# A change to a kernel

A Trainium2 kernel in raw Bass. Each change is traced through the code before it is run; then its result is given, and at the end why.

## The inputs

From the reference program:

~~~python
D_MODEL = 1024
BATCH = 1
SEQ = 1024
DEPTH = 1
HEAD_DIM = 64
MIX_WIDTH = D_MODEL
A_WIDTH = MIX_WIDTH // 2
A_Q_HEADS = A_WIDTH // HEAD_DIM
A_KV_HEADS = A_Q_HEADS // 4
A_GROUP = A_Q_HEADS // A_KV_HEADS
A_KV_WIDTH = A_KV_HEADS * HEAD_DIM
WINDOW = 128
BLOCK = 128
SPAN = BLOCK + 2 * WINDOW
B_WIDTH = MIX_WIDTH - A_WIDTH
B_HEADS = B_WIDTH // (2 * HEAD_DIM)
B_VDIM = 2 * HEAD_DIM
ROPE_THETA = 10000.0
EPS = 1e-6
SCALE = 1.0 / math.sqrt(HEAD_DIM)
NEG = -1e30
IN_SIZES = (A_WIDTH, A_KV_WIDTH, A_KV_WIDTH, A_WIDTH, B_WIDTH, B_WIDTH, B_WIDTH, B_WIDTH)
IN_WIDTH = sum(IN_SIZES)
IN_SPLITS = tuple(int(v) for v in np.cumsum(IN_SIZES)[:-1])
kernel_name = "hymba_swa_sink_diffattn_adaln_encoder"
_drawn_inputs = setup_inputs
def setup_inputs(seed: int = 0) -> dict:
    key = jax.random.key(seed)
    ks = jax.random.split(key, 20)
    f32 = jnp.float32
    nrm = lambda k, shape, s: jax.random.normal(k, shape, f32) * s
    L = DEPTH
    return {
        "x": nrm(ks[0], (BATCH, SEQ, D_MODEL), 1.0),
        "c": nrm(ks[1], (BATCH, D_MODEL), 1.0),
        "positions": (jnp.arange(SEQ, dtype=jnp.int32)[None, :]
                      + jax.random.randint(ks[2], (BATCH, 1), 0, 4096, dtype=jnp.int32)),
        "w_ada": nrm(ks[3], (L, D_MODEL, 3 * D_MODEL), D_MODEL ** -0.5),
        "b_ada": nrm(ks[4], (L, 3 * D_MODEL), 0.02),
        "norm_gain": 1.0 + nrm(ks[5], (L, D_MODEL), 0.05),
        "w_in": nrm(ks[6], (L, D_MODEL, IN_WIDTH), D_MODEL ** -0.5),
        "q_norm_a": 1.0 + nrm(ks[7], (L, HEAD_DIM), 0.05),
        "k_norm_a": 1.0 + nrm(ks[8], (L, HEAD_DIM), 0.05),
        "sink_a": nrm(ks[9], (L, A_Q_HEADS), 0.5),
        "q_norm_b": 1.0 + nrm(ks[10], (L, HEAD_DIM), 0.05),
        "k_norm_b": 1.0 + nrm(ks[11], (L, HEAD_DIM), 0.05),
        "lambda_q1": nrm(ks[12], (L, HEAD_DIM), 0.1),
        "lambda_k1": nrm(ks[13], (L, HEAD_DIM), 0.1),
        "lambda_q2": nrm(ks[14], (L, HEAD_DIM), 0.1),
        "lambda_k2": nrm(ks[15], (L, HEAD_DIM), 0.1),
        "subln_gain": 1.0 + nrm(ks[16], (L, B_VDIM), 0.05),
        "w_out": nrm(ks[17], (L, MIX_WIDTH, D_MODEL), MIX_WIDTH ** -0.5),
    }
def setup_inputs(seed=0):
    import zlib
    import numpy as np
    out = dict(_drawn_inputs(seed))
    spreads = {}
    factors = {'b_ada': 3.169,
     'norm_gain': 3.053,
     'q_norm_a': 8.0,
     'k_norm_a': 8.0,
     'sink_a': 8.0,
     'q_norm_b': 8.0,
     'k_norm_b': 8.0,
     'lambda_q1': 8.0,
     'lambda_k1': 6.333,
     'lambda_q2': 64.0,
     'lambda_k2': 8.0,
     'subln_gain': 3.91}
    for name, (base, spread) in spreads.items():
        noise = np.random.default_rng([zlib.crc32(name.encode()), seed]).standard_normal(out[name].shape)
        drawn = base * np.exp(spread * noise) if base else spread * noise
        out[name] = __import__('jax').numpy.asarray(drawn.astype(out[name].dtype))
    for name, factor in factors.items():
        out[name] = (out[name] * factor).astype(out[name].dtype)
    return out
~~~

## The kernel

This version passes the check below. Parts that the changes do not touch are left out, as marked.

~~~python
import numpy as np
from contextlib import ExitStack
import concourse.bass as bass
from concourse import mybir
F32 = mybir.dt.float32
F32R = mybir.dt.float32r
I32 = mybir.dt.int32
ACT = mybir.ActivationFunctionType
ALU = mybir.AluOpType
AXX = mybir.AxisListType.X
P = 128
S = 1024
D = 1024
HD = 64
NT = S // P
NK = D // P
CW = 512
HB = 4
HA = 8
GA = 2
NFULL = 6
NPROJ = (NFULL + 1) * NT
EPS = 1e-6
LAMBDA_INIT = 0.2
ROPE_THETA = 10000.0
MAGIC = 1.5 * 2.0 ** 23
PI_IN = 3.1415925
MASKED = -2.0 ** 100
def columns(parts):
    at, out = 0, {}
    for name, n in parts:
        out[name] = (at, at + n)
        at += n
    return out, at
PARAMS, N_PARAMS = columns((("gain", 4 * HD), ("gain_swapped", 4 * HD), ("sink", HA), ("subln", 2 * HD),
                            ("lambdas", 4 * HD), ("c", NK), ("b_shift", NK), ("b_scale", NK),
                            ("norm_gain", NK)))
CONSTS, N_CONSTS = columns((("identity", P), ("halves", HD), ("ones", P), ("band", 3 * P), ("inv_freq", HD // 2),
                            ("gain_scale", 4 * HD), ("swap_scale", 4 * HD)))
def two_pi_parts():
    rest, parts = 2 * np.pi, []
    for _ in range(3):
        step = 2.0 ** (np.floor(np.log2(rest)) - 8)
        parts.append(float(np.floor(rest / step) * step))
        rest -= parts[-1]
    return parts + [float(np.float32(rest))]
def hymba_kernel(nc, x, w_ada, w_in, w_kv, w_out, params, positions, b_gate, consts, out, debug=None):
    gates_dram = nc.dram_tensor("gates_dram", [S, D], F32, kind="Internal").ap()
    mem = ExitStack()
    def sb(name, shape, dt=F32):
        return mem.enter_context(nc.sbuf_tensor(name, shape, dt))
    def sem(name):
        return mem.enter_context(nc.semaphore(name))
    def phase_tensors(makers):
        with ExitStack() as scope:
            return [scope.enter_context(nc.sbuf_tensor(n, s, d)) for n, s, d in makers]
    with mem:
# ... lines 58 to 65 left out
        def const(name):
            return cst[:, CONSTS[name][0]:CONSTS[name][1]]
        def param(name):
            return par[:, PARAMS[name][0]:PARAMS[name][1]]
        first = [("qk_b", [P, 2, NT, CW], F32), ("v_b", [P, NT, CW], F32)]
        (qk_b, v_b, h_hi, h_lo, w_hi, w_lo, w_raw, sq, rot, cos_sin, tab, stat) = phase_tensors(first + [
            ("h_hi", [P, NK, S], F32R), ("h_lo", [P, NK, S], F32R),
            ("w_hi", [P, NK, CW], F32R), ("w_lo", [P, NK, CW], F32R),
            ("w_raw", [P, 4, CW], F32), ("sq", [P, 2, CW], F32), ("rot", [P, 2, CW], F32),
            ("cos_sin", [P, 2, NT, HD // 2], F32), ("tab", [P, 2, NT, HD], F32),
            ("stat", [P, 4, NT, HA], F32)])
        _, mod_acc, x_in, x_sq = phase_tensors([("hold_qkv", [P, 3, NT, CW], F32), ("mod_acc", [P, 2 * D], F32),
                                                ("x_in", [P, 4, D], F32), ("x_sq", [P, D], F32)])
# ... lines 79 to 101 left out
        ps = [mem.enter_context(nc.psum_tensor(f"ps{i}", [P, 2, 512], F32)) for i in range(4)]
        acc = [ps[i // 2][:, i % 2, :] for i in range(4)]
        silu_c, scale_a, shift_b = small[:, 0:8], small[:, 8:16], small[:, 16:24]
# ... lines 105 to 111 left out
        x_t = [v_b[:, :, :].rearrange("p t c -> p (t c)").rearrange("p (k s) -> p k s", k=NK // 2),
               q_a[:, :, :].rearrange("p t c -> p (t c)").rearrange("p (k s) -> p k s", k=NK // 2)]
# ... lines 114 to 122 left out
        x_recip, x_normed, x_turned, x_kept = sem("x_recip"), sem("x_normed"), sem("x_turned"), sem("x_kept")
        setup_dve, setup_act, trig_step = sem("setup_dve"), sem("setup_act"), sem("trig_step")
        mod_cols, mod_done = sem("mod_cols"), sem("mod_done")
        h_affine, h_split, h_ready = sem("h_affine"), sem("h_split"), sem("h_ready")
# ... lines 127 to 162 left out
        groups = ((0, 1), (1, 4), (4, 8))
# ... lines 164 to 166 left out
        def heads(ap, n):
            return ap.rearrange("p (h d) -> p h d", h=n)
        def wait_apart(name, engine, semaphore, value):
            engine.wait_ge(semaphore, value)
            if not isinstance(value, int):
                engine.sem_inc(carrier[name], 1)
        STEP0 = 6
        def steps(engine, step, after_exponentials):
            for s in range(STEP0):
                step(0, s, True)
            with engine.Fori(0, HB - 1) as h:
                for s in range(STEP0, STEP0 + NT):
                    step(h, s, True)
            for s in range(STEP0, STEP0 + NT):
                step(HB - 1, s, s < NT)
                if s == NT:
                    after_exponentials()
        def tile_steps(engine, step):
            def both(i0):
                for parity in range(2):
                    for s in range(4):
                        step(i0 + parity, parity, s)
# ... lines 189 to 196 left out
        def token_steps(engine, step):
            def both(pair):
                for parity in range(2):
                    step(pair, parity)
            both(0)
            with engine.Fori(1, NT // 2 - 1) as pair:
                both(pair)
            both(NT // 2 - 1)
        def exists(i):
            return not isinstance(i, int) or 0 <= i < NT
        def n_keys(i):
            return 2 if isinstance(i, int) and i in (0, NT - 1) else 3
        def pair_before(i, s):
            return (i, s - 1) if s else (i - 1, 3)
        def head_q(h):
            return qk_b[:, 0, :, bass.ds(h * P, P)].rearrange("p t (c d) -> p t c d", c=2)
        def head_k(h):
            return qk_b[:, 1, :, bass.ds(h * P, P)].rearrange("p t (c d) -> p t c d", c=2)
        block = mem.enter_context(nc.Block())
        @block.sync
        def _(sp):
# ... lines 218 to 222 left out
            for k in range(NK):
# ... lines 224 to 231 left out
                else:
                    sp.wait_ge(x_turned, k - 3)
                    sp.dma_start(x_in[:, k % 4, :], x[k * P:(k + 1) * P, :]).then_inc(x_loaded[k % 4], 16)
            with sp.Fori(0, NFULL - 1) as ci:
# ... lines 236 to 251 left out
            def gates_load(t, parity):
                sp.dma_start(gates[:, parity, :], gates_dram[bass.ds(t * P, P), :]).then_inc(gates_in[parity], 16)
            def x_load(t, parity):
                sp.dma_start(x_res[:, parity, :], x[bass.ds(t * P, P), :]).then_inc(x_in_again[parity], 16)
# ... lines 256 to 263 left out
            def token(pair, parity):
                t = 2 * pair + parity
                if exists(t + 2):
                    sp.wait_ge(c_cat, 2 * t + 2)
                    gates_load(t + 2, parity)
                sp.wait_ge(c_out, t + 1)
                sp.dma_start(out[bass.ds(t * P, P), :], o_out[:, parity, :]).then_inc(stored[parity], 16)
                if exists(t + 2):
                    x_load(t + 2, parity)
# ... lines 273 to 276 left out
        def _(pool):
            def rope(place, n_heads, t, m):
                n = n_heads * HD
                v = place.rearrange("p (h e d) -> p h e d", h=n_heads, e=2)
# ... lines 281 to 289 left out
                wait_apart("pool", pool, rot_step, 3 * m + 3)
                pool.tensor_tensor(place, sq[:, t % 2, 0:n], rot[:, t % 2, 0:n], ALU.add).then_inc(rope_done, 1)
            def tables(g, m0):
                wait_apart("pool", pool, rope_done, ROPE0 + m0)
                gain = heads(param("gain"), 4)[:, bass.ds(g, 1), :].rearrange("p o (e d) -> p o e d", e=2)
                swap = heads(param("gain_swapped"), 4)[:, bass.ds(g, 1), :].rearrange("p o (e d) -> p o e d", e=2)
                for i, w in enumerate((gain, swap)):
                    for e in range(2):
                        dst = tab[:, i, :, :].rearrange("p t (e d) -> p t e d", e=2)[:, :, e, :]
                        pool.tensor_tensor(dst, cos_sin[:, i, :, :],
                                           w[:, :, e, :].broadcast_to([P, NT, HD // 2]),
                                           ALU.mult).then_inc(table_done, 1)
            def norm_chunk(ci, g, place, n_heads):
                tables(g, g * NT)
                wait_apart("pool", pool, table_done, 4 * g + 4)
                for t in range(NT):
                    wait_apart("pool", pool, bank_free[t % 4], 2 * ci + t // 4 + 1 + BANK0)
                    rope(place(t), n_heads, t, g * NT + t)
# ... lines 308 to 330 left out
            def hi(dst, src, done):
                one = ones
                while len(one.shape) < len(src.shape):
                    one = one.unsqueeze(1)
                pool.tensor_tensor(dst, src, one.broadcast_to(list(src.shape)), ALU.mult).then_inc(done, 1)
            def lo(dst, src, high, done):
                pool.tensor_tensor(dst, src, high.bitcast(F32), ALU.subtract).then_inc(done, 1)
            def stage_high(h, c):
                if c == 0:
                    wait_apart("pool", pool, b_set, 6 * h)
                hi(q_st[:, :, c, 0, :], head_q(h)[:, :, c, :], b_stage)
                hi(q_st[:, :, c, 2, :], head_q(h)[:, :, c, :], b_stage)
                hi(k_st[:, :, c, 0, :], head_k(h)[:, :, c, :], b_stage)
            def stage_low(h):
                wait_apart("pool", pool, b_stage, 10 * h - 4)
                for c in range(2):
                    lo(q_st[:, :, c, 1, :], head_q(h)[:, :, c, :], q_st[:, :, c, 0, :], b_stage)
                    lo(k_st[:, :, c, 1, :], head_k(h)[:, :, c, :], k_st[:, :, c, 0, :], b_stage)
            def stage_v(h, half):
                r = slice(4 * half, 4 * half + 4)
                v = v_b[:, r, bass.ds(h * P, P)]
                hi(v_hi[:, r, :], v, b_v)
                wait_apart("pool", pool, b_v, 4 * h + 2 * half + 1)
                lo(v_lo[:, r, :], v, v_hi[:, r, :], b_v)
            def combine(h, s):
                wait_apart("pool", pool, b_small, 2 * (NT * h + s) + 2)
                pool.tensor_tensor(prob[:, 0, 1, :], prob[:, 0, 1, :],
                                   bst[:, 6, s % NT:s % NT + 1].broadcast_to([P, S]), ALU.mult
                                   ).then_inc(b_scaled, 1)
                wait_apart("pool", pool, b_scaled, 4 * h + s // 2 + 1)
                pool.tensor_tensor(prob[:, 0, 0, :], prob[:, 0, 0, :], prob[:, 0, 1, :], ALU.add
                                   ).then_inc(b_attn[0], 1)
# ... lines 363 to 394 left out
            def stage_qa(i):
                if i >= 1:
                    pool.wait_ge(a_qset, 4 * i)
                else:
                    pool.wait_ge(b_set, 6 * HB)
                q = heads(q_a[:, i, :], HA)
                hi(qa_st[:, :, 0, :], q, a_qst)
                hi(qa_st[:, :, 2, :], q, a_qst)
                pool.wait_ge(a_qst, 3 * i + 1)
                lo(qa_st[:, :, 1, :], q, qa_st[:, :, 0, :], a_qst)
            def stage_va(i, g):
                if i >= 1:
                    pool.wait_ge(a_pv, 2 * i - 1 + g)
                k0 = max(i - 1, 0)
                v = kv_a[:, k0:k0 + n_keys(i), 2 * HD + g * HD:2 * HD + (g + 1) * HD]
                hi(va_st[:, 0:n_keys(i), g, 0, :], v, a_vst)
                pool.wait_ge(a_vst, 4 * i + 2 * g + 1)
                lo(va_st[:, 0:n_keys(i), g, 1, :], v, va_st[:, 0:n_keys(i), g, 0, :], a_vst)
            def split_wo(k):
                pool.wait_ge(wo_in[k % 2], 16 * (k // 2 + 1))
                hi(wo_hi[:, k, :], wo_raw[:, k % 2, :], wo_split)
                pool.wait_ge(wo_split, 2 * k + 1)
                lo(wo_lo[:, k, :], wo_raw[:, k % 2, :], wo_hi[:, k, :], wo_split)
# ... lines 418 to 422 left out
            def squares(t):
                if t >= 2:
                    pool.wait_ge(c_ssq, t - 1)
                yb = heads(y_b[:, t, :], HB)
                pool.tensor_tensor(y_sq[:, t % 2, :, :], yb, yb, ALU.mult).then_inc(c_sq, 1)
# ... lines 428 to 439 left out
            def gain(t):
                wait_apart("pool", pool, c_norm, t + 1)
                yb = y_b[:, bass.ds(t, 1), :].rearrange("p o (h d) -> p (o h) d", h=HB)
                pool.tensor_tensor(yb, yb, param("subln").unsqueeze(1).broadcast_to([P, HB, 2 * HD]), ALU.mult
                                   ).then_inc(c_gain, 1)
            def gated(t, pair, parity):
                wait_apart("pool", pool, gates_in[parity], 16 * pair + 16)
                if exists(t - 2):
                    wait_apart("pool", pool, c_turn, t - 1)
                pool.tensor_tensor(y_cat[:, parity, 0:CW], q_a[:, bass.ds(t, 1), :].rearrange("p o c -> p (o c)"),
                                   gates[:, parity, 0:CW], ALU.mult).then_inc(c_cat, 1)
                wait_apart("pool", pool, c_gain, t + 1)
                pool.tensor_tensor(y_cat[:, parity, CW:D], y_b[:, bass.ds(t, 1), :].rearrange("p o c -> p (o c)"),
                                   gates[:, parity, CW:D], ALU.mult).then_inc(c_cat, 1)
            def token(pair, parity):
                t = 2 * pair + parity
                if exists(t + 2):
                    gain(t + 2)
                    gated(t + 2, pair + 1, parity)
                wait_apart("pool", pool, c_scaled, t + 1)
                wait_apart("pool", pool, x_in_again[parity], 16 * pair + 16)
                pool.tensor_tensor(o_out[:, parity, :], o_out[:, parity, :], x_res[:, parity, :], ALU.add
                                   ).then_inc(c_out, 1)
            for t in range(2):
                gain(t)
            pool.wait_ge(a_pv, 2 * NT)
            for t in range(2):
                gated(t, 0, t)
            token_steps(pool, token)
        @block.scalar
        def _(act):
            act.wait_ge(load, 48)
            act.activation(silu_c, param("c"), ACT.Silu).then_inc(setup_act, 1)
            def split_w(k):
                act.wait_ge(w_loaded[k % 4], 16 * (k // 4 + 1))
                act.activation(w_hi[:, k, :], w_raw[:, k % 4, :], ACT.Copy).then_inc(w_hi_done, 1)
            def square(k):
                act.wait_ge(x_loaded[k % 4], 16 * (k // 4 + 1))
                act.activation(x_sq[:, :], x_in[:, k % 4, :], ACT.Square, accum_out=x_ssq[:, k:k + 1]
                               ).then_inc(x_squared, 1)
            square(0)
            for k in range(NK):
                if k < 4:
                    split_w(k)
                act.wait_ge(x_mean, k + 1)
                act.activation(x_std[:, k:k + 1], x_ms[:, k:k + 1], ACT.Sqrt).then_inc(x_root, 1)
                if k + 1 < NK:
                    square(k + 1)
                act.wait_ge(x_turned, k + 1)
                for half in range(2):
                    act.activation(x_t[half][:, :, k * P:(k + 1) * P], ps[2 + k % 2][:, half, :].rearrange(
                        "p (k s) -> p k s", k=4), ACT.Copy).then_inc(x_kept, 1)
            for k in range(4, NK):
                split_w(k)
            act.wait_ge(mod_done, 2)
            act.wait_ge(x_kept, 2 * NK)
            for a, b in groups:
                for k in range(NK):
                    place = x_t[k // 4][:, k % 4, a * P:b * P]
                    act.activation(place, place, ACT.Identity, bias=shift_b[:, k:k + 1],
                                   scale=scale_a[:, k:k + 1]).then_inc(h_affine, 1)
            act.wait_ge(setup_dve, 4)
            act.activation(cos_sin[:, 0, :, :].rearrange("p t d -> p (t d)"), ang_c, ACT.Sin).then_inc(setup_act, 1)
            act.activation(cos_sin[:, 1, :, :].rearrange("p t d -> p (t d)"), ang_r, ACT.Sin).then_inc(setup_act, 1)
            act.wait_ge(setup_act, 3)
            def refill(ci, n):
                for k in range(NK):
                    if k < NK - 1:
                        act.wait_ge(w_slot_free, (NK - 1) * ci + k + 1)
                    else:
                        act.wait_ge(proj_done, NT * ci + NT)
                    act.wait_ge(w_loaded[k % 4], 32 * ci + 16 * (k // 4) + 48)
                    act.activation(w_hi[:, k, 0:n], w_raw[:, k % 4, 0:n], ACT.Copy).then_inc(w_hi_done, 1)
            def norm_tile(ci, t, m, n):
                act.wait_ge(proj_done, NT * ci + t + 1)
                act.wait_ge(rope_done, m + t + 1)
                act.activation(sq[:, t % 2, 0:n], acc[t % 4][:, 0:n], ACT.Square).then_inc(squared, 1)
                act.wait_ge(ssq_done, 2 * (m + t) + 2)
                act.activation(stat[:, 2, t, 0:n // HD], stat[:, 1, t, 0:n // HD], ACT.Sqrt).then_inc(std_done, 1)
            def copy_tile(ci, t):
                act.wait_ge(proj_done, NT * ci + t + 1)
                act.activation(v_b[:, t, :], acc[t % 4], ACT.Copy).then_inc(bank_free[t % 4], 1)
            def gate_tile(ci, t):
                act.wait_ge(proj_done, NT * ci + t + 1)
                act.wait_ge(gate_stored[t % 2], (ci - 3) * (16 * NT // 2) + 16 * (t // 2) + 16)
                act.activation(sq[:, t % 2, :], acc[t % 4], ACT.Silu).then_inc(bank_free[t % 4], 1)
                act.wait_ge(bank_free[t % 4], 2 * ci + t // 4 + 1 + BANK0)
                act.dma_start(gates_dram[t * P:(t + 1) * P, bass.ds((ci - 3) * CW, CW)], sq[:, t % 2, :]
                              ).then_inc(gate_stored[t % 2], 16)
# ... lines 529 to 554 left out
            act.wait_ge(proj_done, NPROJ)
            for place, src in ((0, 0), (2, 0)):
                act.activation(q_st[:, :, :, place, :], head_q(0), ACT.Copy).then_inc(b_first_hi, 1)
                if place == 0:
                    act.activation(k_st[:, :, :, 0, :], head_k(0), ACT.Copy).then_inc(b_first_hi, 1)
            def set_copy(h, n):
                act.wait_ge(b_set, 6 * h + n + 1)
                act.activation((q1t, q2t, kt)[n % 3][:, n // 3, :],
                               ps[n % 2][:, :, :].rearrange("p a c -> p (a c)"), ACT.Copy).then_inc(b_set_act, 1)
            for n in (0, 2, 4):
                set_copy(0, n)
            def o_copy(h, s, new):
                if s % 2 == 1 and s >= 5 and (new or s < NT + 5):
                    m = (s - 5) // 2
                    act.wait_ge(b_pv, 4 * h + m + 1)
                    act.activation(o_tb[:, m % 2, :], ps[3][:, 0, (m % 2) * 2 * P:(m % 2 + 1) * 2 * P], ACT.Copy
                                   ).then_inc(b_ot, 1)
            def step(h, s, new):
                g = NT * h + s
                if s >= 2 and (new or s < NT + 2):
                    act.wait_ge(b_turn, g - 1)
                    act.activation(at_hi[:, :, (s - 2) // 2 % 2, (s % 2) * P:(s % 2 + 1) * P],
                                   ps[2][:, :, :].rearrange("p a (k s) -> p (a k) s", k=4), ACT.Copy
                                   ).then_inc(b_hi, 1)
                if not new:
                    o_copy(h, s, new)
                    return
                for c in range(2):
                    act.wait_ge(b_max, 2 * g + c + 1)
                    act.activation(prob[:, s % 2, c, :], ps[c][:, :, :].rearrange("p a c -> p (a c)"), ACT.Exp,
                                   bias=bst[:, c, s % NT:s % NT + 1],
                                   accum_out=bst[:, 2 + c, s % NT:s % NT + 1]).then_inc(b_exp, 1)
                if s == NT - 1 and not (isinstance(h, int) and h == HB - 1):
# ... lines 588 to 590 left out
            def keys_a():
                act.wait_ge(a_kset, 1)
                act.activation(kta[:, 0, :], ps[0][:, :, :].rearrange("p a c -> p (a c)"), ACT.Copy
                               ).then_inc(a_kt_act, 1)
            steps(act, step, keys_a)
            def q_copy(i, parity, half):
                act.wait_ge(a_qset, 4 * i + 2 * half + 1)
                act.activation(qa1[:, parity, 4 * half:4 * half + 4, :].rearrange("p h s -> p (h s)"),
                               ps[3][:, 1, :], ACT.Copy).then_inc(a_qt_act, 1)
            def step_a(i, parity, s):
                n = 4 * i + s
                bi, bs = pair_before(i, s)
                if exists(bi):
                    nk = n_keys(bi)
                    act.wait_ge(a_turn, n)
                    act.activation(pt_hi[:, bs // 2, 0:nk, (bs % 2) * 2 * P:(bs % 2 + 1) * 2 * P].rearrange(
                        "p k (h s) -> p h k s", h=2), ps[2][:, :, 0:nk * P].rearrange("p h (k s) -> p h k s", k=nk),
                        ACT.Copy).then_inc(a_hi, 1)
                if exists(i):
                    nk = n_keys(i)
# ... lines 611 to 615 left out
                if s % 2 == 0 and exists(i - 1):
                    act.wait_ge(a_pv, 2 * i - 1 + s // 2)
                    act.activation(o_ta[:, 1 - parity, s // 2, :], ps[3][:, 0, :], ACT.Copy).then_inc(a_ot, 1)
                if s in (1, 2) and exists(i) and exists(i + 1):
                    q_copy(i + 1, 1 - parity, s - 1)
# ... lines 621 to 625 left out
            def root(t0, t1, n):
                act.wait_ge(c_mean, n)
                act.activation(y_stat[:, 2, t0:t1, :], y_stat[:, 1, t0:t1, :], ACT.Sqrt).then_inc(c_std, 1)
# ... lines 629 to 631 left out
            def y_hi(t, parity):
                act.wait_ge(c_turn, t + 1)
                act.activation(yt_hi[:, parity, :, :].rearrange("p k s -> p (k s)"),
                               ps[2][:, :, :].rearrange("p a c -> p (a c)"), ACT.Copy).then_inc(c_hi, 1)
            def token(pair, parity):
                t = 2 * pair + parity
                if exists(t + 1):
                    y_hi(t + 1, 1 - parity)
# ... lines 640 to 643 left out
        def _(dve):
            dve.memset(ones, 1.0).then_inc(setup_dve, 1)
            dve.memset(gate_row[:, :], 0.0).then_inc(gate_zero, 1)
            dve.wait_ge(load, 48)
            dve.tensor_tensor(param("gain"), param("gain"), const("gain_scale"), ALU.mult).then_inc(setup_dve, 1)
            dve.tensor_tensor(param("gain_swapped"), param("gain_swapped"), const("swap_scale"), ALU.mult
                              ).then_inc(setup_dve, 1)
            n_trig = [0]
            def link(instruction):
                n_trig[0] += 1
                instruction.then_inc(trig_step, 1)
                dve.wait_ge(trig_step, n_trig[0])
            link(dve.tensor_copy(ident_r[:, :], const("identity")))
            link(dve.tensor_copy(pos_f, pos_i))
            link(dve.tensor_tensor(ang.rearrange("p (t d) -> p t d", t=NT),
                                   pos_f.unsqueeze(2).broadcast_to([P, NT, HD // 2]),
                                   const("inv_freq").unsqueeze(1).broadcast_to([P, NT, HD // 2]), ALU.mult))
            def whole_turns(turn):
                link(dve.tensor_scalar(ang_n, ang, 1.0 / (2 * np.pi), turn, ALU.mult, ALU.add))
                link(dve.tensor_scalar(ang_n, ang_n, MAGIC, MAGIC, ALU.add, ALU.subtract))
            def less_turns(place, which):
                for n in which:
                    link(dve.scalar_tensor_tensor(place, ang_n, -two_pi_parts()[n], ang if n == 0 else place,
                                                  ALU.mult, ALU.add))
            def bounded(place, turn):
                link(dve.tensor_scalar(place, place, turn * 2 * np.pi, PI_IN, ALU.add, ALU.min))
                link(dve.tensor_scalar(place, place, -PI_IN, None, ALU.max))
            def angles(k):
                place, turn = (ang_r, 0.0) if k < 4 else (ang_c, 0.25)
                if k % 4 == 0:
                    whole_turns(turn)
                elif k % 4 < 3:
                    less_turns(place, (2 * (k % 4) - 2, 2 * (k % 4) - 1))
                else:
                    bounded(place, turn)
                if k == NK - 1:
                    dve.tensor_copy(small[:, 80:81], ones).then_inc(setup_dve, 1)
            def low_w(k):
                dve.wait_ge(w_hi_done, k + 1)
                dve.tensor_tensor(w_lo[:, k, :], w_raw[:, k % 4, :], w_hi[:, k, :].bitcast(F32), ALU.subtract
                                  ).then_inc(w_ready, 1)
            acc2 = mod_acc[:, :]
            def sum_ada(k):
                dve.wait_ge(ada_in[k % 4], 16 * (k // 4 + 1))
                if k == 0:
                    dve.wait_ge(setup_act, 1)
                    dve.tensor_scalar(acc2, ada[:, 0, :], silu_c[:, 0:1], None, ALU.mult).then_inc(ada_sum, 1)
                else:
                    dve.wait_ge(ada_sum, k)
                    dve.scalar_tensor_tensor(acc2, ada[:, k % 4, :], silu_c[:, k:k + 1], acc2, ALU.mult, ALU.add
                                             ).then_inc(ada_sum, 1)
            for k in range(NK):
                if 2 * k < NK:
                    sum_ada(2 * k)
                dve.wait_ge(x_squared, k + 1)
                dve.tensor_scalar(x_ms[:, k:k + 1], x_ssq[:, k:k + 1], 1.0 / D, EPS, ALU.mult, ALU.add
                                  ).then_inc(x_mean, 1)
                if k < 4:
                    low_w(k)
                angles(k)
                dve.wait_ge(x_root, k + 1)
                dve.reciprocal(x_rstd[:, k:k + 1], x_std[:, k:k + 1]).then_inc(x_recip, 1)
                dve.wait_ge(x_recip, k + 1)
                dve.tensor_scalar(x_in[:, k % 4, :], x_in[:, k % 4, :], x_rstd[:, k:k + 1], None, ALU.mult
                                  ).then_inc(x_normed, 1)
                if 2 * k < NK:
                    sum_ada(2 * k + 1)
            for k in range(4, NK):
                low_w(k)
            dve.wait_ge(mod_cols, 1)
            dve.tensor_tensor(shift_b, ps[0][:, 0, 0:8], param("b_shift"), ALU.add).then_inc(mod_done, 1)
            link(dve.tensor_tensor(scale_a, ps[0][:, 0, 8:16], param("b_scale"), ALU.add))
            dve.scalar_tensor_tensor(scale_a, scale_a, 1.0, param("norm_gain"), ALU.add, ALU.mult
                                     ).then_inc(mod_done, 1)
            for n, (a, b) in enumerate(groups):
                for half in range(2):
                    dve.wait_ge(h_affine, NK * n + 4 * half + 4)
                    dve.tensor_copy(h_hi[:, 4 * half:4 * half + 4, a * P:b * P], x_t[half][:, :, a * P:b * P]
                                    ).then_inc(h_split, 1)
                for half in range(2):
                    dve.wait_ge(h_split, 2 * n + half + 1)
                    low = dve.tensor_tensor(h_lo[:, 4 * half:4 * half + 4, a * P:b * P],
                                            x_t[half][:, :, a * P:b * P],
                                            h_hi[:, 4 * half:4 * half + 4, a * P:b * P].bitcast(F32), ALU.subtract)
                low.then_inc(h_ready, 1)
            def refill(ci, n):
                for k in range(NK):
                    dve.wait_ge(w_hi_done, NK * ci + k + NK + 1)
                    dve.tensor_tensor(w_lo[:, k, 0:n], w_raw[:, k % 4, 0:n], w_hi[:, k, 0:n].bitcast(F32),
                                      ALU.subtract).then_inc(w_ready, 1)
            def norm_tile(ci, t, m, place, n):
                nh = n // HD
                dve.wait_ge(squared, m + t + 1)
                dve.tensor_reduce(stat[:, 0, t, 0:nh], heads(sq[:, t % 2, 0:n], nh), AXX, ALU.add
                                  ).then_inc(ssq_done, 1)
                dve.wait_ge(ssq_done, 2 * (m + t) + 1)
                dve.tensor_scalar(stat[:, 1, t, 0:nh], stat[:, 0, t, 0:nh], 1.0 / HD, EPS, ALU.mult, ALU.add
                                  ).then_inc(ssq_done, 1)
                dve.wait_ge(std_done, m + t + 1)
                dve.reciprocal(stat[:, 3, t, 0:nh], stat[:, 2, t, 0:nh]).then_inc(rstd_done, 1)
                dve.wait_ge(rstd_done, m + t + 1)
                if n < CW:
                    dve.tensor_copy(kv_a[:, t, 2 * HD:4 * HD], acc[t % 4][:, 2 * HD:4 * HD])
                dve.tensor_tensor(heads(place, nh), heads(acc[t % 4][:, 0:n], nh),
                                  stat[:, 3, t, 0:nh].unsqueeze(2).broadcast_to([P, nh, HD]), ALU.mult
                                  ).then_inc(bank_free[t % 4], 1)
            def norm_chunk(ci, m, place, n, next_n):
                for t in range(NT - 1):
                    norm_tile(ci, t, m, place(t), n)
                if next_n:
                    refill(ci, next_n)
                norm_tile(ci, NT - 1, m, place(NT - 1), n)
            with dve.Fori(0, 2) as ci:
                norm_chunk(ci, ci * NT, lambda t: qk_b[:, bass.ds(ci, 1), t, :].rearrange("p o c -> p (o c)"),
                           CW, CW)
            for k in range(NK):
                dve.wait_ge(gate_loaded[k % 4], 16 * (k // 4 + 1))
                dve.wait_ge(gate_sum, k) if k else dve.wait_ge(gate_bias, 16)
                dve.scalar_tensor_tensor(gate_row[:, :], gate_in[:, k % 4, :], silu_c[:, k:k + 1],
                                         gate_row[:, :], ALU.mult, ALU.add).then_inc(gate_sum, 1)
            lam = param("lambdas").rearrange("p (a b d) -> p a b d", a=2, b=2)
            link(dve.tensor_tensor(lam[:, :, 0, :], lam[:, :, 0, :], lam[:, :, 1, :], ALU.mult))
            dve.tensor_reduce(lam_sum, lam[:, :, 0, :], AXX, ALU.add).then_inc(setup_dve, 1)
            dve.tensor_scalar(param("subln"), param("subln"), 1.0 - LAMBDA_INIT, None, ALU.mult
                              ).then_inc(setup_dve, 1)
            refill(2, CW)
# ... lines 770 to 775 left out
            dve.wait_ge(setup_act, 4)
            link(dve.tensor_scalar(neg_sink, param("sink"), -1.0, None, ALU.mult))
            link(dve.tensor_scalar(neg_lam, lam_exp[:, 1:2], lam_exp[:, 0:1], -LAMBDA_INIT, ALU.subtract, ALU.add))
            for n, (st, src) in enumerate(((q_st, head_q(0)), (k_st, head_k(0)))):
                dve.wait_ge(b_first_hi, n + 1)
                dve.tensor_tensor(st[:, :, :, 1, :], src, st[:, :, :, 0, :].bitcast(F32), ALU.subtract
                                  ).then_inc(b_first_lo, 1)
            def set_copy(h, n):
                dve.wait_ge(b_set, 6 * h + n + 1)
                dve.tensor_copy((q1t, q2t, kt)[n % 3][:, n // 3, :],
                                ps[n % 2][:, :, :].rearrange("p a c -> p (a c)")).then_inc(b_set_dve, 1)
            for n in (1, 3, 5):
                set_copy(0, n)
            def write_y(h, s):
                if s % 2 == 1 and s >= 7:
                    m = (s - 7) // 2
                    dve.wait_ge(b_back, 4 * h + m + 1)
                    dve.tensor_tensor(y_b[:, 2 * (m % 4):2 * (m % 4) + 2, bass.ds((h + m // 4) * P, P)],
                                      ps[3][:, 1, (m % 2) * 2 * P:(m % 2 + 1) * 2 * P].rearrange(
                                          "p (t d) -> p t d", t=2),
                                      bst[:, 4, 2 * (m % 4):2 * (m % 4) + 2].unsqueeze(2).broadcast_to([P, 2, P]),
                                      ALU.mult).then_inc(b_y, 1)
            def step(h, s, new):
# ... lines 799 to 805 left out
                if s >= 2 and (new or s < NT + 2):
                    dve.wait_ge(b_hi, g - 1)
                    place = slice((s % 2) * P, (s % 2 + 1) * P)
                    dve.tensor_tensor(at_lo[:, :, (s - 2) // 2 % 2, place],
                                      ps[2][:, :, :].rearrange("p a (k s) -> p (a k) s", k=4),
                                      at_hi[:, :, (s - 2) // 2 % 2, place].bitcast(F32), ALU.subtract
                                      ).then_inc(b_lo, 1)
                write_y(h, s)
# ... lines 814 to 823 left out
                if s % 2 == 1:
                    dve.wait_ge(b_small, 2 * g + 2)
                    dve.scalar_tensor_tensor(prob[:, 1, 0, :], prob[:, 1, 1, :], bst[:, 6, j:j + 1],
                                             prob[:, 1, 0, :], ALU.mult, ALU.add).then_inc(b_attn[1], 1)
            def keys_a():
                dve.wait_ge(a_kset, 2)
                dve.tensor_copy(kta[:, 1, :], ps[1][:, :, :].rearrange("p a c -> p (a c)")).then_inc(a_kt_dve, 1)
            steps(dve, step, keys_a)
            def q_copy(i, parity, half):
                dve.wait_ge(a_qset, 4 * i + 2 * half + 2)
                dve.tensor_copy(qa2[:, parity, 4 * half:4 * half + 4, :].rearrange("p h s -> p (h s)"),
                                ps[3][:, 1, :]).then_inc(a_qt_dve, 1)
            def step_a(i, parity, s):
# ... lines 837 to 847 left out
                if s == 3 and exists(i):
                    dve.wait_ge(a_neg, n + 1)
                    dve.tensor_tensor(ast[:, parity, 3, :], ast[:, parity, 1, :], param("sink"), ALU.add
                                      ).then_inc(a_sink, 1)
                if s == 1 and exists(i - 2):
# ... lines 853 to 858 left out
                if exists(bi):
                    nk = n_keys(bi)
                    place = pt_hi[:, bs // 2, 0:nk, (bs % 2) * 2 * P:(bs % 2 + 1) * 2 * P]
                    low = pt_lo[:, bs // 2, 0:nk, (bs % 2) * 2 * P:(bs % 2 + 1) * 2 * P]
                    dve.wait_ge(a_hi, n)
                    dve.tensor_tensor(low.rearrange("p k (h s) -> p h k s", h=2),
                                      ps[2][:, :, 0:nk * P].rearrange("p h (k s) -> p h k s", k=nk),
                                      place.rearrange("p k (h s) -> p h k s", h=2).bitcast(F32), ALU.subtract
                                      ).then_inc(a_lo, 1)
                if s == 0 and exists(i - 1):
                    dve.wait_ge(a_sink_exp, i)
                    dve.tensor_tensor(ast[:, 1 - parity, 5, :], ast[:, 1 - parity, 4, :], ast[:, 1 - parity, 2, :],
                                      ALU.add).then_inc(a_den, 1)
                    dve.wait_ge(a_den, 2 * i - 1)
                    dve.reciprocal(ast[:, 1 - parity, 6, :], ast[:, 1 - parity, 5, :]).then_inc(a_den, 1)
# ... lines 874 to 884 left out
            def sums(t, parity):
                dve.wait_ge(c_sq, t + 1)
                dve.tensor_reduce(y_stat[:, 0, bass.ds(t, 1), :].rearrange("p o h -> p (o h)"),
                                  y_sq[:, parity, :, :], AXX, ALU.add).then_inc(c_ssq, 1)
            def means(t0, t1, n):
                dve.wait_ge(c_ssq, t1)
                dve.tensor_scalar(y_stat[:, 1, t0:t1, :], y_stat[:, 0, t0:t1, :], 1.0 / (2 * HD), EPS,
                                  ALU.mult, ALU.add).then_inc(c_mean, 1)
            def reciprocals(t0, t1, n):
                dve.wait_ge(c_std, n)
                dve.reciprocal(y_stat[:, 3, t0:t1, :], y_stat[:, 2, t0:t1, :]).then_inc(c_rstd, 1)
                dve.wait_ge(c_rstd, n)
            def normed(t):
                yb = y_b[:, bass.ds(t, 1), :].rearrange("p o (h d) -> p (o h) d", h=HB)
                rstd = y_stat[:, 3, bass.ds(t, 1), :].rearrange("p o h -> p (o h)")
                dve.tensor_tensor(yb, yb, rstd.unsqueeze(2).broadcast_to([P, HB, 2 * HD]), ALU.mult
                                  ).then_inc(c_norm, 1)
# ... lines 902 to 907 left out
            def y_low(t, parity):
                dve.wait_ge(c_hi, t + 1)
                dve.tensor_tensor(yt_lo[:, parity, :, :].rearrange("p k s -> p (k s)"),
                                  ps[2][:, :, :].rearrange("p a c -> p (a c)"),
                                  yt_hi[:, parity, :, :].rearrange("p k s -> p (k s)").bitcast(F32), ALU.subtract
                                  ).then_inc(c_lo, 1)
            def token(pair, parity):
                t = 2 * pair + parity
                if exists(t + 2):
                    normed(t + 2)
                if exists(t + 1):
                    y_low(t + 1, 1 - parity)
                dve.wait_ge(c_mm, t + 1)
                if exists(t - 2):
                    dve.wait_ge(stored[parity], 16 * pair)
                dve.tensor_tensor(o_out[:, parity, :], ps[parity][:, :, :].rearrange("p a c -> p (a c)"),
                                  gate_row[:, :], ALU.mult).then_inc(c_scaled, 1)
            reciprocals(NT - 2, NT, 2)
            y_low(0, 0)
            token_steps(dve, token)
        @block.tensor
        def _(pe):
            ident = const("identity")
            pe.wait_ge(load, 48)
            pe.wait_ge(setup_dve, 3)
            def turn_x(t):
                pe.wait_ge(x_normed, t + 1)
                if t >= 2:
                    pe.wait_ge(x_kept, 2 * (t - 1))
                for k in range(NK):
                    last = pe.transpose(ps[2 + t % 2][:, k // 4, (k % 4) * P:(k % 4 + 1) * P],
                                        x_in[:, t % 4, k * P:(k + 1) * P], ident)
                last.then_inc(x_turned, 1)
            for t in range(5):
                turn_x(t)
            pe.wait_ge(ada_sum, NK)
            for j in range(16):
                last = pe.matmul(ps[0][:, 0, j:j + 1], mod_acc[:, j * P:(j + 1) * P], ones, start=True, stop=True)
            last.then_inc(mod_cols, 1)
            for t in range(5, NT):
                turn_x(t)
            pe.wait_ge(mod_done, 2)
            def proj_chunk(ci, n):
                for t in range(NT):
                    pe.wait_ge(bank_free[t % 4], 2 * ci + t // 4 + BANK0)
                    if t in (0, 1, 4):
                        pe.wait_ge(h_ready, (0, 1, 4).index(t) + 1)
                    tok = slice(t * P, (t + 1) * P)
                    for k in range(NK):
                        if t == 0:
                            pe.wait_ge(w_ready, NK * ci + k + 1)
                        pe.matmul(acc[t % 4][:, 0:n], h_hi[:, k, tok], w_hi[:, k, 0:n], start=(k == 0), stop=False)
                        pe.matmul(acc[t % 4][:, 0:n], h_hi[:, k, tok], w_lo[:, k, 0:n], start=False, stop=False)
                        last = pe.matmul(acc[t % 4][:, 0:n], h_lo[:, k, tok], w_hi[:, k, 0:n], start=False,
                                         stop=(k == NK - 1))
                        if t == NT - 1 and k < NK - 1:
                            last.then_inc(w_slot_free, 1)
                    last.then_inc(proj_done, 1)
            with pe.Fori(0, NFULL) as ci:
                proj_chunk(ci, CW)
            pe.wait_ge(gate_sum, NK)
            for half in range(2):
                last = pe.matmul(ps[2][:, half, :], const("ones"), gate_row[:, half * 512:(half + 1) * 512],
                                 start=True, stop=True)
            last.then_inc(gate_mm, 1)
            proj_chunk(NFULL, 4 * HD)
            def sets(h, which):
# ... lines 975 to 994 left out
            def scores(h, j, c):
                if j == 0:
                    pe.wait_ge(b_set_act, 3 * h + 3)
                    pe.wait_ge(b_set_dve, 3 * h + (1 if c == 0 else 3))
                else:
                    pe.wait_ge(b_exp, 2 * (NT * h + j) + c - 1)
                q = slice(j * P, (j + 1) * P)
                for half in range(2):
                    kk = kt[:, c, half * 512:(half + 1) * 512]
                    pe.matmul(ps[c][:, half, :], q1t[:, c, q], kk, start=True, stop=False)
                    last = pe.matmul(ps[c][:, half, :], q2t[:, c, q], kk, start=False, stop=True)
                last.then_inc(b_qk, 1)
            def turn(h, j):
                pe.wait_ge(b_attn[j % 2], 4 * h + j // 2 + 1)
                if not (isinstance(h, int) and h == 0 and j == 0):
                    pe.wait_ge(b_lo, NT * h + j)
                for k in range(NT):
                    last = pe.transpose(ps[2][:, k // 4, (k % 4) * P:(k % 4 + 1) * P],
                                        prob[:, j % 2, 0, k * P:(k + 1) * P], ident)
                last.then_inc(b_turn, 1)
# ... lines 1015 to 1029 left out
            def back(h, m):
                pe.wait_ge(b_ot, 4 * h + m + 1)
                pe.wait_ge(b_y, 4 * h + m + Y0)
                for t in range(2):
                    last = pe.transpose(ps[3][:, 1, (2 * (m % 2) + t) * P:(2 * (m % 2) + t + 1) * P],
                                        o_tb[:, m % 2, t * P:(t + 1) * P], ident)
                last.then_inc(b_back, 1)
# ... lines 1037 to 1059 left out
            def keys_a():
                pe.wait_ge(a_kst, 4)
                pe.wait_ge(b_exp, 2 * NT * HB)
                for g in range(GA):
                    for t in range(NT):
                        last = pe.transpose(ps[g][:, t // 4, (t % 4) * P:(t % 4 + 1) * P].bitcast(F32R),
                                            ka_st[:, t, g, :, :].rearrange("p a d -> p (a d)"), ident_r[:, :])
                    last.then_inc(a_kset, 1)
# ... lines 1068 to 1102 left out
            def turn_a(i, s):
                n = 4 * i + s
                pe.wait_ge(a_exp, 2 * n + 2)
                if not (isinstance(i, int) and n == 0):
                    pe.wait_ge(a_lo, n)
                for hh in range(2):
                    for k in range(n_keys(i)):
                        last = pe.transpose(ps[2][:, hh, k * P:(k + 1) * P],
                                            prob_a[:, 2 * (s % 2) + hh, k * P:(k + 1) * P], ident)
                last.then_inc(a_turn, 1)
            def pv_a(i, g):
                pe.wait_ge(a_lo, 4 * i + 2 * g + 2)
                pe.wait_ge(a_vst, 4 * i + 2 * g + 2)
                if not (isinstance(i, int) and i == 0 and g == 0):
                    pe.wait_ge(a_ot, 2 * i + g)
                nk = n_keys(i)
                for k in range(nk):
                    v = va_st[:, k, g, :, :].rearrange("p a d -> p (a d)")
                    pe.matmul(ps[3][:, 0, :], v, pt_hi[:, g, k, :], start=(k == 0), stop=False)
                    last = pe.matmul(ps[3][:, 0, :], v, pt_lo[:, g, k, :], start=False, stop=(k == nk - 1))
                last.then_inc(a_pv, 1)
            def back_a(i, parity):
                pe.wait_ge(a_ot, 2 * i + 2)
                if exists(i + 2):
                    pe.wait_ge(a_qt_dve, 2 * i + 6)
                else:
                    pe.wait_ge(a_y, i)
                for n in range(2 * 4):
                    last = pe.matmul(ps[3][:, 1, n * HD:(n + 1) * HD],
                                     o_ta[:, parity, n // 4, (n % 4) * P:(n % 4 + 1) * P], const("halves"),
                                     start=True, stop=True)
                last.then_inc(a_back, 1)
# ... lines 1135 to 1160 left out
            def turn_y(t, parity):
                pe.wait_ge(c_cat, 2 * t + 2)
                for k in range(NK):
                    last = pe.transpose(ps[2][:, k // 4, (k % 4) * P:(k % 4 + 1) * P],
                                        y_cat[:, parity, k * P:(k + 1) * P], ident)
                last.then_inc(c_turn, 1)
# ... lines 1167 to 1185 left out
def constants():
    c = np.zeros((P, N_CONSTS), np.float32)
    def put(name, value):
        c[:, CONSTS[name][0]:CONSTS[name][1]] = value
# ... lines 1190 to 1198 left out
    scale = np.repeat(np.float32([HD ** -0.5, 1.0, HD ** -0.5, 1.0]), HD)
    put("gain_scale", scale)
    sign = np.tile(np.repeat(np.float32([-1.0, 1.0]), HD // 2), 4)
    put("swap_scale", scale * sign)
    return c
def kernel(x, c, positions, w_ada, b_ada, norm_gain, w_in, q_norm_a, k_norm_a, sink_a, q_norm_b, k_norm_b,
# ... lines 1205 to 1207 left out
    def a(v):
        return np.ascontiguousarray(np.asarray(v))
# ... lines 1210 to 1212 left out
    def rows(v):
        return np.broadcast_to(v.reshape(1, -1), (P, v.size))
    def cols(v):
        return v.reshape(NK, P).T
# ... lines 1217 to 1229 left out
    args = [nc.dram_tensor(f"in_{n}", v.shape, mybir.dt.from_np(v.dtype), kind="ExternalInput").ap()
            for n, v in arrays.items()]
    out = nc.dram_tensor("out", (S, D), F32, kind="ExternalOutput").ap()
# ... lines 1233 to 1236 left out
~~~

## The check

Each version is built for the chip and then run in the instruction-level simulator with its race detector on. The run must end, and the outputs must be finite and agree with the reference within bounds. A version can fail by a data race, a semaphore race, a deadlock, NaN or inf, wrong values, a read of memory that it has not written, or a refusal by the build. The simulator fills memory that was never written with NaN and refuses most reads of bytes that still belong to an earlier tile. The race detector takes semaphore waits and drains, with what follows from them, as order. Queue order serves between TensorE's matmuls and transposes, except in the row-tile case below; on another engine it does not order a compute instruction's write after an earlier compute instruction's read, whatever the distance. It also counts as data races, when nothing orders them, two engines on one PSUM bank and 32-partition quadrant, reads included; two matmuls from different row tiles of one tiling mode into one bank and quadrant; and two Pool instructions in which different Q7 cores both read or both write the same 16 partitions, the cores being counted from each operand's start partition. A wait on an engine's compute instruction covers its earlier compute instructions. Most reads of SBUF or PSUM bytes last written under another tensor's name are refused, padding included.

## Change 1, to the kernel above

~~~diff
--- before.py
+++ after.py
@@ -477,6 +477,17 @@
                 act.wait_ge(x_loaded[k % 4], 16 * (k // 4 + 1))
                 act.activation(x_sq[:, :], x_in[:, k % 4, :], ACT.Square, accum_out=x_ssq[:, k:k + 1]
                                ).then_inc(x_squared, 1)
+            def keep(k):
+                act.wait_ge(x_turned, k + 1)
+                for half in range(2):
+                    act.activation(x_t[half][:, :, k * P:(k + 1) * P], ps[2 + k % 2][:, half, :].rearrange(
+                        "p (k s) -> p k s", k=4), ACT.Copy).then_inc(x_kept, 1)
+            def affine(n):
+                a, b = groups[n]
+                for k in range(NK):
+                    place = x_t[k // 4][:, k % 4, a * P:b * P]
+                    act.activation(place, place, ACT.Identity, bias=shift_b[:, k:k + 1],
+                                   scale=scale_a[:, k:k + 1]).then_inc(h_affine, 1)
             square(0)
             for k in range(NK):
                 if k < 4:
@@ -485,19 +496,18 @@
                 act.activation(x_std[:, k:k + 1], x_ms[:, k:k + 1], ACT.Sqrt).then_inc(x_root, 1)
                 if k + 1 < NK:
                     square(k + 1)
-                act.wait_ge(x_turned, k + 1)
-                for half in range(2):
-                    act.activation(x_t[half][:, :, k * P:(k + 1) * P], ps[2 + k % 2][:, half, :].rearrange(
-                        "p (k s) -> p k s", k=4), ACT.Copy).then_inc(x_kept, 1)
+                if k >= 1:
+                    keep(k - 1)
+                if k == 5:
+                    act.wait_ge(mod_done, 2)
+                    act.wait_ge(x_kept, 2 * k)
+                    affine(0)
+            keep(NK - 1)
             for k in range(4, NK):
                 split_w(k)
-            act.wait_ge(mod_done, 2)
             act.wait_ge(x_kept, 2 * NK)
-            for a, b in groups:
-                for k in range(NK):
-                    place = x_t[k // 4][:, k % 4, a * P:b * P]
-                    act.activation(place, place, ACT.Identity, bias=shift_b[:, k:k + 1],
-                                   scale=scale_a[:, k:k + 1]).then_inc(h_affine, 1)
+            affine(1)
+            affine(2)
             act.wait_ge(setup_dve, 4)
             act.activation(cos_sin[:, 0, :, :].rearrange("p t d -> p (t d)"), ang_c, ACT.Sin).then_inc(setup_act, 1)
             act.activation(cos_sin[:, 1, :, :].rearrange("p t d -> p (t d)"), ang_r, ACT.Sin).then_inc(setup_act, 1)
@@ -708,13 +718,12 @@
                                   ).then_inc(x_normed, 1)
                 if 2 * k < NK:
                     sum_ada(2 * k + 1)
-            for k in range(4, NK):
-                low_w(k)
-            dve.wait_ge(mod_cols, 1)
-            dve.tensor_tensor(shift_b, ps[0][:, 0, 0:8], param("b_shift"), ALU.add).then_inc(mod_done, 1)
-            link(dve.tensor_tensor(scale_a, ps[0][:, 0, 8:16], param("b_scale"), ALU.add))
-            dve.scalar_tensor_tensor(scale_a, scale_a, 1.0, param("norm_gain"), ALU.add, ALU.mult
-                                     ).then_inc(mod_done, 1)
+                if k == 5:
+                    dve.wait_ge(mod_cols, 1)
+                    dve.tensor_tensor(shift_b, ps[0][:, 0, 0:8], param("b_shift"), ALU.add).then_inc(mod_done, 1)
+                    link(dve.tensor_tensor(scale_a, ps[0][:, 0, 8:16], param("b_scale"), ALU.add))
+                    dve.scalar_tensor_tensor(scale_a, scale_a, 1.0, param("norm_gain"), ALU.add, ALU.mult
+                                             ).then_inc(mod_done, 1)
             for n, (a, b) in enumerate(groups):
                 for half in range(2):
                     dve.wait_ge(h_affine, NK * n + 4 * half + 4)
@@ -726,6 +735,9 @@
                                             x_t[half][:, :, a * P:b * P],
                                             h_hi[:, 4 * half:4 * half + 4, a * P:b * P].bitcast(F32), ALU.subtract)
                 low.then_inc(h_ready, 1)
+                if n == 0:
+                    for k in range(4, NK):
+                        low_w(k)
             def refill(ci, n):
                 for k in range(NK):
                     dve.wait_ge(w_hi_done, NK * ci + k + NK + 1)
@@ -938,13 +950,13 @@
                     last = pe.transpose(ps[2 + t % 2][:, k // 4, (k % 4) * P:(k % 4 + 1) * P],
                                         x_in[:, t % 4, k * P:(k + 1) * P], ident)
                 last.then_inc(x_turned, 1)
-            for t in range(5):
+            for t in range(4):
                 turn_x(t)
             pe.wait_ge(ada_sum, NK)
             for j in range(16):
                 last = pe.matmul(ps[0][:, 0, j:j + 1], mod_acc[:, j * P:(j + 1) * P], ones, start=True, stop=True)
             last.then_inc(mod_cols, 1)
-            for t in range(5, NT):
+            for t in range(4, NT):
                 turn_x(t)
             pe.wait_ge(mod_done, 2)
             def proj_chunk(ci, n):
~~~

### Trace

1. The diff, hunk by hunk.
   - ACT helpers: `keep(k)` copies `ps[2 + k % 2]` into `x_t` and increments `x_kept`. `affine(n)` scales one token group of `x_t` in place and increments `h_affine`.
   - ACT loop: trip k now runs `keep(k - 1)`. Trip 5 waits `mod_done` 2 and `x_kept` 10, then runs `affine(0)`. After the loop come `keep(7)`, the `split_w` calls, the wait `x_kept` 16, and `affine(1)`, `affine(2)`.
   - DVE loop: the `mod_cols` wait and the `shift_b`/`scale_a` work move to the end of trip 5.
   - DVE groups: `low_w(4..7)` moves after group 0 of the split into `h_hi`, `h_lo`.
   - PE: the `mod_acc` matmuls into `ps[0]` now follow `turn_x(3)` instead of `turn_x(4)`.

2. Can the ACT loop lock up? In trip 1 ACT runs `keep(0)`, which needs `x_turned` 1. `turn_x(0)` needs `x_normed` 1, from DVE trip 0, which needs `x_root` 1, given in ACT trip 0. In trip 3 ACT runs `keep(2)`, needing `x_turned` 3; `turn_x(2)` needs `x_normed` 3 and `x_kept` 2, given by `keep(0)`. `turn_x(3)` needs `x_kept` 4, given by `keep(1)` in trip 2. Nothing in these trips waits on a later ACT instruction.

3. Does trip 5 lock up? ACT waits `mod_done` 2 after its Sqrt 5, `square(6)` and `keep(4)`.
   - `square(6)` needs the x load that waits `x_turned` 3, already reached.
   - `keep(4)` needs `x_turned` 5. PE issues `turn_x(4)` after `ada_sum` 8. DVE runs `sum_ada(2k)` and `sum_ada(2k + 1)` for k below 4, so all eight are issued by the end of DVE trip 3. `turn_x(4)` also needs `x_kept` 6, given by `keep(2)` in ACT trip 3.
   - DVE trip 5 needs `x_root` 6, which ACT has issued, and `mod_cols` 1, which precedes `turn_x(4)` on PE.
   So `mod_done` reaches 2. The ada load conditions are left out, but the printed chain has no cycle.

4. Are the counts right? At trip 5 the calls `keep(0..4)` have been made: 5 × 2 = 10, equal to `2 * k`. `affine(0)` gives `h_affine` 8, and DVE group 0 waits 4 and 8. `affine(1)` brings 16 and `affine(2)` 24, as `NK * n + 4 * half + 4` expects. `link` counts in program order on DVE, so the moved link keeps `trig_step` consistent.

5. Does `affine(0)` touch what `keep` later writes? It rewrites columns 0:128 of `x_t`; `keep(5..7)` writes columns 640:1024. They are disjoint. Its scalars are complete under `mod_done` 2, and the token columns it reads are complete under `x_kept` 10.

6. Does `low_w(4..7)` in its new place wait for something behind it? It waits `w_hi_done` 5 to 8, from ACT's `split_w(4..7)`, which precede `affine(1)`. DVE group 1 follows `low_w`. No cycle shows; the weight load waits are left out.

7. Now the first use of `h_hi`. `phase_tensors` opens its scope and lets it go, so the second call takes the same addresses. The first list starts with `qk_b` (2 × 8 × 512 × 4 = 32 KiB) and `v_b` (16 KiB), then `h_hi` (32 KiB). The second starts with `hold_qkv` (3 × 8 × 512 × 4 = 48 KiB), then `mod_acc` (8 KiB), `x_in` (4 × 4 KiB) and `x_sq` (4 KiB).
   Thus `h_hi` covers KiB 48 to 80, `mod_acc` 48 to 56, `x_in` 56 to 72, `x_sq` 72 to 76. Row k of `h_hi` is 4 KiB: rows 0 and 1 lie on `mod_acc`, rows 2 to 5 on `x_in` slots 0 to 3, row 6 on `x_sq`.

8. What DVE writes there in group 0: `dve.tensor_copy(h_hi[:, 4 * half:4 * half + 4, a * P:b * P]`, with a, b = 0, 1. Half 0 writes the first 512 bytes of rows 0 to 3, so of `x_in` slots 0 and 1. Half 1 writes the first 512 bytes of rows 4 to 7, so of slots 2 and 3 and of `x_sq`. Who still reads those bytes?
   - `mod_acc`: the matmuls are covered by DVE's wait `mod_cols` 1.
   - `x_sq`: DVE trip 7 waited `x_squared` 8, past the last `square`.
   - Slots 0 and 1: read last by `turn_x(4)` and `turn_x(5)`. DVE trip 7 waits `x_root` 8. ACT issues that Sqrt after `keep(5)` waited `x_turned` 6. Both turns are covered.

9. Slots 2 and 3 are read last by `turn_x(6)` and `turn_x(7)`, whose transposes take `x_in[:, t % 4, k * P:(k + 1) * P]`. Is there a wait that puts half 1 after them? DVE's last waits up to there are `x_root` 8, `x_recip` 8 and `h_affine` 4 and 8. `h_affine` 8 is now reached in ACT trip 5, which knows only `x_turned` 5. The Sqrt behind `x_root` 8 precedes `keep(6)`, so it carries only `x_turned` 6. The waits for `x_turned` 7 and 8 are in `keep(6)` and `keep(7)`, after that Sqrt, and no DVE instruction before half 1 waits on their results.
   In the other direction, `turn_x(7)` starts on `x_normed` 8, which DVE increments just before the group 0 copies. The first transpose of `turn_x(7)` reads columns 0:128 of slot 3, exactly the 512 bytes that `h_hi[:, 5, 0:128]` replaces. The Trainium skill's overview says that engines are independent and synchronize only through semaphores, so nothing orders this read and this write.

10. What used to order it: the removed single wait `act.wait_ge(x_kept, 2 * NK)` before every affine put all eight turns ahead of `h_affine` 4. It now stands only before `affine(1)`.

11. Remaining places. `h_lo` lies at KiB 80 to 112, past `x_sq`; what else shares it is in part left out. On `ps[0]`, PE's later projection still waits `mod_done` 2, and the turns use `ps[2]` and `ps[3]`, so the DVE read of `ps[0]` meets no PE write. `affine` and `keep` share ACT with legal operands as before.

12. Weighing: deadlock, counts and PSUM close. The missing order between `turn_x(6)`, `turn_x(7)` and the half 1 copy into `h_hi` exists on every schedule. Wrong values, or a read of bytes under another name, could follow from an unlucky timing, but they rest on that same race. The forecast is a data race in SBUF between PE reading `x_in` and DVE writing `h_hi`.

Verdict before the run: it fails with a data race (chance of passing: 4 in 100).

### Result

The version failed with a data race.

~~~text
RaceCondition: Single-core race (core 0)
WRITE(h_hi) without proper synchronization with prior op READ(x_in) which is PE instruction #65, but this WRITE is only synchronized with PE instructions through #64.
Prior Instruction I-3615 :  PE Matmult wait:S[x_kept]>=10 out=[dt.float32@ps2_set:[[1024, 128], [1, 128]]] in=[dt.float32@cst_set:[[1248, 128], [1, 128]], dt.float32@x_in_set+2048:[[4096, 128], [1, 128]]] start_tensor_calc=True stop_tensor_calc=True is_transpose=True tile_size=(128, 128) tile_position=(0, 0) 
Current Instruction I-2331 : DVE TensorCopy wait:S[h_affine]>=8 out=[dt.float32r@h_hi_set+4096:[[8192, 128], [1024, 4], [1, 128]]] in=[dt.float32@q_a_set:[[4096, 128], [1024, 4], [1, 128]]]  update:S[h_split]++1
~~~

## Trying a fix

Step 9 found this fault. The prior read, `x_in_set+2048` with `x_kept` >= 10, is `turn_x(6)` on slot 2. The current write, `h_hi_set+4096` behind `h_affine` >= 8, is half 1. Before it, DVE needs `x_turned` 8, which also covers `turn_x(7)`.

~~~diff
--- before.py
+++ after.py
@@ -725,4 +725,5 @@
                     dve.scalar_tensor_tensor(scale_a, scale_a, 1.0, param("norm_gain"), ALU.add, ALU.mult
                                              ).then_inc(mod_done, 1)
+            dve.wait_ge(x_turned, NK)
             for n, (a, b) in enumerate(groups):
                 for half in range(2):
~~~

The eighth `x_turned` increment follows every transpose that reads `x_in`, and `turn_x(7)` follows `x_normed` 8, so DVE's own last accesses are ordered too. No cycle forms: `turn_x(7)` needs `x_normed` 8, already issued by DVE, and `x_kept` 12 from `keep(5)`. No count moves, and `affine(0)` stays early. What remains is a tensor or a load condition in a left-out part, such as what else shares `h_lo`; that risk is small. Chance of passing: 90 in 100.

The patched version passed the check.

The run confirms that the wait closes the race and brings no deadlock, on the simulator only; the patched version was not run on a chip. The patch cures the fault, and `affine(0)` stays early. It adds a little more order than needed: half 0 of group 0 also waits, though `x_turned` 6 already covered it, so its overlap with `turn_x(6)` and `turn_x(7)` is given up. A wait before half 1 alone was not tried.

## Why change 1 failed

Tensors that share bytes have no order of their own: a write under the new name must be ordered after the last reads and writes under the old one, and where these are on another engine, as here, that takes a semaphore path. The rule comes from the code and the message; the Trainium skill's overview says that engines synchronize only through semaphores.

In the passing kernel `act.wait_ge(x_kept, 2 * NK)` stood before every affine, so `h_affine` implied all eight turns.

A run on a chip could go wrong too: DVE may overwrite normalised `x` before PE reads it (not run).

The trace in hindsight. The forecast was right. Step 9 decided it, on the addresses from step 7 and the wait of step 10, which `affine(0)` now precedes. Step 10 calls that wait removed, but the diff keeps the line `act.wait_ge(x_kept, 2 * NK)` and moves `affine(0)` ahead of it, as the step's last sentence says. The result settles step 7's reading that the second `phase_tensors` call reuses addresses, since the message pairs `h_hi` with `x_in`. The patched version, which differs by one wait, also bears out the deadlock and count checks of steps 2, 3, 4 and 6 in the simulator. Steps 3, 6 and 11 touched left-out load conditions and tensors and said so. The `turn_x(7)` pair on slot 3 lacked the same order by the printed code, though the message does not show it.

To carry over. When work is moved ahead of a wait for a whole loop, list every write into reused addresses that relied on that wait, and check that each old reader and writer, up to its last trip, is still ordered before it.
